# A change to a kernel

A Trainium2 kernel in Tile for eight cores. Each change is traced through the code before it is run; then its result is given, and at the end why.

## The inputs

From the reference program:

~~~python
D_MODEL = 1024
BATCH = 1
SEQ = 512
DEPTH = 2
GRID_W = 64
N_MIXERS = 2
NA_HEADS = 16
NA_HEAD_DIM = D_MODEL // NA_HEADS
NA_ROWS_MAX = 8
NA_KW = 16
NA_QB = 16
NA_KC = NA_QB + NA_KW
NEG_INF = -1e30
RW_HEAD = 64
RW_HEADS = D_MODEL // RW_HEAD
RW_DECAY_LORA = max(32, int(round(1.8 * D_MODEL ** 0.5 / 32)) * 32)
RW_ICLR_LORA = max(32, int(round(1.8 * D_MODEL ** 0.5 / 32)) * 32)
RW_GATE_LORA = max(32, int(round(0.6 * D_MODEL ** 0.8 / 32)) * 32)
RW_GN_EPS = 64e-5
D_FF = 2816
LN_EPS = 1e-5
DN_ALPHA = (2 * DEPTH) ** 0.25
DN_BETA = (8 * DEPTH) ** -0.25
kernel_name = "hybrid_natten_rwkv7_macaron_deepnorm"
_drawn_inputs = setup_float32
def setup_float32(seed: int = 0) -> dict:
    key = jax.random.key(0)
    ks = iter(jax.random.split(key, 32))
    D, F = D_MODEL, D_FF
    n_a = (DEPTH + 1) // 2
    n_b = DEPTH // 2
    nrm = lambda shape, s: jax.random.normal(next(ks), shape, jnp.float32) * s
    return {
        'x': nrm((BATCH, SEQ, D), 1.0),
        'ffn_w_in': nrm((DEPTH, 2, D, 2 * F), D ** -0.5),
        'ffn_w_out': nrm((DEPTH, 2, F, D), F ** -0.5 * DN_BETA),
        'ln_g': 1.0 + nrm((DEPTH, 3, D), 0.02),
        'ln_b': nrm((DEPTH, 3, D), 0.02),
        'na_w_qkv': nrm((n_a, D, 3 * D), D ** -0.5),
        'na_b_qkv': nrm((n_a, 3 * D), 0.02),
        'na_rpb': nrm((n_a, NA_HEADS, 2 * NA_ROWS_MAX - 1, 2 * NA_KW - 1), 0.02),
        'na_w_o': nrm((n_a, D, D), D ** -0.5 * DN_BETA),
        'na_b_o': nrm((n_a, D), 0.02),
        'rw_mix': jax.random.uniform(next(ks), (n_b, 6, D), jnp.float32),
        'rw_w_rkv': nrm((n_b, 3, D, D), D ** -0.5),
        'rw_w0': jax.random.uniform(next(ks), (n_b, 2, D), jnp.float32, -6.0, 0.0),
        'rw_w1': nrm((n_b, 2, D, RW_DECAY_LORA), D ** -0.5),
        'rw_w2': nrm((n_b, 2, RW_DECAY_LORA, D), 0.5 * RW_DECAY_LORA ** -0.5),
        'rw_a0': nrm((n_b, 2, D), 0.1),
        'rw_a1': nrm((n_b, 2, D, RW_ICLR_LORA), D ** -0.5),
        'rw_a2': nrm((n_b, 2, RW_ICLR_LORA, D), 0.5 * RW_ICLR_LORA ** -0.5),
        'rw_g1': nrm((n_b, D, RW_GATE_LORA), D ** -0.5),
        'rw_g2': nrm((n_b, RW_GATE_LORA, D), RW_GATE_LORA ** -0.5),
        'rw_k_k': 0.85 + nrm((n_b, D), 0.02),
        'rw_k_a': 1.0 + nrm((n_b, D), 0.02),
        'rw_r_k': nrm((n_b, RW_HEADS, RW_HEAD), 0.1),
        'rw_lnx_g': 1.0 + nrm((n_b, D), 0.02),
        'rw_lnx_b': nrm((n_b, D), 0.02),
        'rw_w_out': nrm((n_b, D, D), D ** -0.5 * DN_BETA),
    }
def setup_float32(seed=0):
    import zlib
    import numpy as np
    out = dict(_drawn_inputs(seed))
    spreads = {}
    factors = {'na_b_qkv': 6.971,
     'na_rpb': 33.338,
     'na_b_o': 3.519,
     'rw_w1': 8.0,
     'rw_w2': 8.0,
     'rw_a0': 7.185,
     'rw_k_k': 64.0,
     'rw_k_a': 8.0,
     'rw_lnx_g': 28.653,
     'rw_lnx_b': 27.211}
    for name, (base, spread) in spreads.items():
        noise = np.random.default_rng([zlib.crc32(name.encode()), seed]).standard_normal(out[name].shape)
        drawn = base * np.exp(spread * noise) if base else spread * noise
        out[name] = __import__('jax').numpy.asarray(drawn.astype(out[name].dtype))
    for name, factor in factors.items():
        out[name] = (out[name] * factor).astype(out[name].dtype)
    return out
def setup_inputs():
    return {k: jnp.asarray(v).astype(jnp.bfloat16) for k, v in setup_float32(0).items()}
~~~

## The kernel

This version passes the check below. Parts that the changes do not touch are left out, as marked.

~~~python
import math
from concourse import mybir
import concourse.bass as bass
BF = mybir.dt.bfloat16
F32 = mybir.dt.float32
ACT = mybir.ActivationFunctionType
ALU = mybir.AluOpType
AX = mybir.AxisListType
C8 = ("core_a", "core_b", "hbm")
G8 = [list(range(8))]
ALPHA = 4 ** 0.25
LN_EPS = 1e-5
GN_EPS = 64e-5
DECAY_C = math.exp(-0.5)
# ... lines 15 to 32 left out
def kernel(tc, ins, outs):
    nc = tc.nc
    out = outs[0]
    pid = nc.partition_id()
# ... lines 37 to 42 left out
    ):
        def bank(dt=F32, n=512):
            return pp.tile([128, n], dt, tag="ps", name="ps")
        flip = [0]
        def evac(o, i, eng=None):
            if eng is None:
                eng = "av"[flip[0] % 2]
                flip[0] += 1
            if eng == "v":
                nc.vector.tensor_copy(o, i)
            else:
                nc.scalar.copy(o, i)
        def open_pool(name, bufs):
            g = tc.sbuf_pool(name=name, bufs=bufs, reuse_waits="tile")
# ... lines 57 to 60 left out
        def after_(i, after, why="order"):
            if after is not None:
                tc.add_manual_dep(i.ins, after.ins.name, SYNC, reason=why)
            return i
        def dma(o, i, after=None):
            return after_(nc.sync.dma_start(out=o, in_=i), after, "load order")
        wz = cp.tile([128, 512], BF, name="wz")
        nc.vector.memset(wz[:], 0.0)
        def warm(n, src=None):
            ps = bank()
            src = wz[:] if src is None else src
            for _ in range(n):
                nc.tensor.matmul(ps[:, 0:src.shape[-1]], wz[:, 0:128], src, start=True, stop=True)
# ... lines 74 to 78 left out
        ident = cp.tile([128, 128], BF, name="ident")
        nc.gpsimd.tensor_copy(ident[:], ident_f[:])
        w_in, w_out = {}, {}
        def load_win(l, s, after=None):
# ... lines 83 to 89 left out
        def load_wout(l, s, after=None):
# ... lines 91 to 95 left out
        xin_pool = tc.sbuf_pool(name="xinp", bufs=1, reuse_waits="tile")
# ... lines 97 to 118 left out
        rpb_d = nc.dram_tensor("rpb_pad", [1008], BF)
# ... lines 120 to 130 left out
        xg = [new_xg(0), new_xg(1)]
# ... lines 132 to 149 left out
        vf = cp.tile([128, 9], F32, name="vf")
# ... lines 151 to 160 left out
        def rsqrt(v, shape, pool, nm):
            I32 = mybir.dt.int32
            y = pool.tile(shape, F32, name=nm + "y", tag=nm + "y")
            t = pool.tile(shape, F32, name=nm + "t", tag=nm + "t")
            nc.vector.tensor_scalar(y[:].bitcast(I32), v[:].bitcast(I32), -0.5, float(0x5F3759DF), op0=ALU.mult, op1=ALU.add)
            for _ in range(2):
                nc.vector.tensor_tensor(t[:], y[:], y[:], ALU.mult)
                nc.vector.scalar_tensor_tensor(t[:], t[:], -0.5, v[:], op0=ALU.mult, op1=ALU.mult)
                nc.vector.scalar_tensor_tensor(y[:], t[:], 1.5, y[:], op0=ALU.add, op1=ALU.mult)
            return y
# ... lines 171 to 180 left out
        def ln_b_(l, s, state, h, xbf):
            T = 32
# ... lines 183 to 206 left out
        def all_gather(dst, src):
            with tc.collective(replica_groups=G8, shared_outs=[dst], sems=1) as cc:
                inc = cc.remote_dma_broadcast_einops(dst, src, remote_sem=cc.sems[0], repeat="R p f -> S p R f")
                cc.wait_inc(cc.sems[0], inc, acquire=[dst])
        def all_to_all(dst, src):
            with tc.collective(replica_groups=G8, shared_outs=[dst], sems=1) as cc:
                inc = cc.remote_dma_broadcast_einops(dst, src, remote_sem=cc.sems[0], rearrange="R p S f -> S p R f")
                cc.wait_inc(cc.sems[0], inc, acquire=[dst])
# ... lines 215 to 222 left out
        marks = {}
        class Ffn:
# ... lines 225 to 259 left out
            def s2(self, h):
                wo, hT = w_out[self.l, self.s], self.hT[h]
                part = fp.tile([128, 8, 8, 32], BF, name="part", tag="part")
                for jp in range(4):
# ... lines 264 to 269 left out
                    evac(part[:, :, jp * 2:jp * 2 + 2, :].rearrange("p s j t -> p j s t"),
                         ps[:].rearrange("p (j s t) -> p j s t", j=2, s=8))
                self.recv[h] = fp.tile([128, 8, 256], BF, name="recv", tag="recv")
                all_to_all(self.recv[h][:], part[:].rearrange("p s j t -> p s (j t)"))
            def s3a(self, h):
                zp = bank()
                for r in range(8):
                    i = nc.tensor.matmul(zp[:, 0:256], i025[:], self.recv[h][:, r, :], start=(r == 0), stop=(r == 7))
                    marks.setdefault(("sum", self.l, self.s, h), i)
                self.st[h] = ln_a(zp[:, 0:256].rearrange("p (j t) -> p j t", j=8), h)
            def s3b(self, h):
                l, s = self.l, self.s
                xbf = fp.tile([128, 8, 32], BF, name="xbf", tag="xbf") if (l, s) != (1, 0) else own[:, h]
                upd = ln_b(l, 0 if s == 0 else 2, self.st[h], h, xbf[:])
                if self.final is None:
# ... lines 285 to 299 stand in the diff
                for r in range(8):
                    i = nc.tensor.matmul(zp[:, j * 32:(j + 1) * 32], wmat[:, r, j * 128:(j + 1) * 128], orv[:, r, :],
                                         start=(r == 0), stop=(r == 7))
                    marks.setdefault(mark, i)
            return ln_a(zp[:, 0:256].rearrange("p (j t) -> p j t", j=8), h)
        def own_b(l, st, h):
            xbf = fp.tile([128, 8, 32], BF, name="xbf", tag="xbf")
            upd = ln_b(l, 1, st, h, xbf[:])
            x = gather_x(h, xbf[:].rearrange("p j t -> p (j t)"))
            upd()
            return x
# ... lines 311 to 319 left out
        def att_loads():
            dma(rpb_row[:, 32:32 + 930], ins["na_rpb"].rearrange("a h r c -> a (h r c)"))
            dma(rpb_d[:].rearrange("(o n) -> o n", o=1), rpb_row[:])
            for hf in range(2):
                t = at1.tile([128, 296], BF, name=f"rpbx{hf}")
                for h in range(2):
                    base = 32 + h * 465 + (4 - hf * 4) * 31 - 16
                    src = bass.AP(tensor=rpb_d, offset=base, ap=[[31, 4], [1, 16], [1, 272]])
                    dma(t[h * 64:h * 64 + 64, 0:272], src)
                rpb_x.append(t)
        def att_masks():
# ... lines 331 to 347 left out
            for n in range(4):
                qs = at1.tile([128, 1], F32, name=f"qs{n}")
# ... lines 350 to 357 left out
        def att_bias():
            for n in range(4):
                off = KC0[n] - 16 * n + 16
                for hf in range(2):
                    src = bass.AP(tensor=rpb_x[hf][:].tensor, offset=rpb_x[hf][:, off:off + 1].offset, ap=[list(rpb_x[hf][:].ap[0]), [31, 8], [1, 32]])
                    after_(nc.vector.tensor_tensor(bt[:, hf, n], src, msk[:, n:n + 1, :].to_broadcast([128, 8, 32]), ALU.add), marks["sum", 0, 0, 1])
# ... lines 364 to 389 left out
        def att_core(op1, ap):
# ... lines 391 to 418 left out
            orv = op1.tile([128, 2, 8, 32], BF, name="orv")
            opss = []
            for t in range(4):
# ... lines 422 to 440 left out
                if np_ == 1:
                    ob = ap.tile([128, 256], BF, name="ob", tag="ob")
# ... lines 443 to 446 left out
        def to_channels(tok, pool, nm, n):
            w = pool.tile([128, n, 2, 64], BF, name=nm + "w", tag=nm + "w")
            nc.vector.tensor_copy(w[:], tok.rearrange("p (i h o) -> p i h o", h=2, o=1).to_broadcast([128, n, 2, 64]))
            ps = bank()
            for i in range(n):
                nc.tensor.matmul(ps[:, i * 128:(i + 1) * 128], w[:, i].rearrange("p h c -> p (h c)"), ident[:], start=True, stop=True)
            return ps
        def mm_heads(o, lhsT, rhs, first=True):
            for e in HS:
                nc.tensor.matmul(o(e), lhsT(e), rhs(e), start=first, stop=True, skip_group_check=not first)
        def zero_bank():
            ps = bank()
            nc.tensor.matmul(ps[:], ident[:], zeros[:], start=True, stop=True, skip_group_check=True)
            return ps
        def c8(t):
            return t[:].rearrange("p (c t) -> p c t", t=64)
        def rwkv(f10, xbf_own, op1):
            pg1, pre = open_pool("rwpre", 1)
# ... lines 465 to 486 stand in the diff
                    nc.tensor.matmul(acc[u][:, h * 256:(h + 1) * 256].rearrange("p (r t) -> p r t", r=8), w[:, u, j, :], src[h][:, :, j, :],
                                     start=False, stop=True, skip_group_check=True)
            for u in (1, 0, 2):
                acc[u] = zero_bank()
            for u in (1, 0, 2):
                x_part(u, xg, w_rkv, 0)
                if u == 1:
# ... lines 494 to 530 stand in the diff
                nc.tensor.matmul(nps[:, i * 2:i * 2 + 2], ksq[:, i * 128:(i + 1) * 128], hsel[:], start=True, stop=True)
# ... lines 532 to 562 stand in the diff
            Lx = [[op1.tile([128, 8, 64], BF, name=f"L{z}{q}") for q in range(2)] for z in range(2)]
            Ltx = [[op1.tile([128, 8, 64], BF, name=f"Lt{z}{q}") for q in range(2)] for z in range(2)]
            Xx = [[op1.tile([128, 8, 64], BF, name=f"X{z}{q}") for q in range(2)] for z in range(2)]
            Dt = op1.tile([128, 2, 8], F32, name="Dt")
            kz = [pre.tile([128, 512], BF, name=f"kz{z}") for z in range(2)]
            Ep = [pre.tile([128, 8, 66], BF, name=f"Ep{z}") for z in range(2)]
            En = [pre.tile([128, 8, 66], BF, name=f"En{z}") for z in range(2)]
# ... lines 570 to 663 stand in the diff
            ig1, inv = open_pool("rwinv", 1)
            ig2, ap = open_pool("rwinv2", 2)
            gh = [inv.tile([128, 8, 2, 64], BF, name=f"gh{z}") for z in range(2)]
            qT = [inv.tile([128, 512], BF, name=f"qT{z}") for z in range(2)]
# ... lines 668 to 700 stand in the diff
                    c = k if z == 0 else 7 - k
                    cs = slice(c * 64, (c + 1) * 64)
                    if k < 7:
# ... lines 704 to 745 stand in the diff
        for u in range(3):
            dma(w_qkv[:, :, u, :], ins["na_w_qkv"][0, :, bass.ds(pid * 128 + u * 1024, 128)].rearrange("(j p) n -> p j n", p=128))
        nc.gpsimd.memset(qbd[:], 0.0)
        x_half(0)
        att_masks()
        rwp = wp
        w_rkv = rwp.tile([128, 3, 8, 128], BF, name="wrkv")
        lw = rwp.tile([128, 8, 416], BF, name="lw")
        rkv2 = rwp.tile([128, 3, 8, 128], BF, name="wrkv2")
        lw2 = rwp.tile([128, 8, 416], BF, name="lw2")
        w2z = rwp.tile([128, 2, 128], BF, name="w2z")
        a2z = rwp.tile([128, 2, 128], BF, name="a2z")
        g2 = rwp.tile([128, 2, 128], BF, name="g2")
        mixh = rwp.tile([128, 6, 8], BF, name="mixh")
        def load_rkv(after):
# ... lines 761 to 783 left out
        for u, mi in ((1, 2), (0, 0), (2, 3)):
            fills += mix_w(w_rkv[:, u], rkv2[:, u], mi, 128)
        for c0, cn, mi in ((0, 128, 1), (128, 128, 4), (256, 160, 5)):
            fills += mix_w(lw[:, :, c0:c0 + cn], lw2[:, :, c0:c0 + cn], mi, cn)
        hself = rwp.tile([128, 2], F32, name="hself")
        hsel = rwp.tile([128, 2], BF, name="hsel")
        hsel64 = rwp.tile([128, 2], BF, name="hsel64")
        vh = rwp.tile([128, 4], F32, name="vh")
        ka = rwp.tile([128, 2], F32, name="ka")
        bdf = rwp.tile([128, 128], F32, name="bdf")
        bd1 = rwp.tile([128, 128], BF, name="bd1")
        bd64 = rwp.tile([128, 128], BF, name="bd64")
        bdrk = rwp.tile([128, 128], BF, name="bdrk")
        mk = rwp.tile([128, 2, 2, 64], BF, name="mk")
        mkl = rwp.tile([128, 2, 64], BF, name="mkl")
# ... lines 799 to 804 stand in the diff
            nc.gpsimd.memset(w2z[:], 0.0)
            nc.gpsimd.memset(a2z[:], 0.0)
            nc.gpsimd.tensor_scalar(mixh[:].rearrange('p m j -> p (m j)'), mxf[:, 0:48], 1.0, None, op0=ALU.mult)
            nc.gpsimd.memset(hself[:], 0.0)
# ... lines 809 to 811 left out
            nc.gpsimd.tensor_scalar(hsel64[:], hself[:], 1.0 / 64, None, op0=ALU.mult)
            nc.gpsimd.tensor_scalar(vh[:], vf[:, 0:4], 0.5, None, op0=ALU.mult)
            nc.gpsimd.tensor_scalar(ka[:, 0:1], vf[:, 5:6], 0.5, None, op0=ALU.mult)
            nc.gpsimd.tensor_scalar(ka[:, 1:2], vf[:, 5:6], -0.5, 1.0, op0=ALU.mult, op1=ALU.add)
# ... lines 816 to 819 left out
            nc.gpsimd.tensor_scalar(bd64[:], bdf[:], 1.0 / 64, None, op0=ALU.mult)
            nc.gpsimd.tensor_scalar(bdrk[:], bdf[:], vf[:, 6:7], None, op0=ALU.mult)
            mf = rwp.tile([128, 128], BF, name="mf")
            for z in range(2):
                sg = 1 if z == 0 else -1
                for q in range(3):
# ... lines 826 to 829 left out
                        nc.gpsimd.affine_select(mf[:], bd1[:], pattern=[[-sg, 128]], compare_op=ALU.is_ge, fill=0.0,
                                                base=-1, channel_multiplier=sg)
                    for e in HS:
                        nc.gpsimd.tensor_copy(mk[e, z, q, :] if q < 2 else mkl[e, z, :], mf[e, e])
# ... lines 834 to 839 stand in the diff
            nc.gpsimd.memset(zeros[:], 0.0)
        def setup_b():
            nc.gpsimd.tensor_copy(bqf[:], mxf[:, 56:59])
            nc.gpsimd.tensor_scalar(bqf[:, 0:1], bqf[:, 0:1], 0.125, None, op0=ALU.mult)
            nc.gpsimd.tensor_scalar(lnb2[:], mxf[:, 48:56], 1.0 / ALPHA, None, op0=ALU.mult)
            nc.gpsimd.tensor_tensor(lnb2[:], lnb2[:], lnf[:, 1, 0, 0, :], ALU.add)
        f = Ffn(0, 0)
        f.s1_first(xg[0])
        x_half(1)
        f.s2(0)
        f.s1(1, xg[1], (0, 1))
# ... lines 851 to 853 left out
        f.s1(1, xg[1], (2,))
# ... lines 855 to 871 left out
        orv = att_core(at1, at2)
        sts = [own_a(w_o, orv[:, h], h, ("own0", h)) for h in range(2)]
        load_win(1, 0, marks["own0", 0])
        xs = [own_b(0, sts[h], h) for h in range(2)]
# ... lines 876 to 892 left out
        rw_wo = wp.tile([128, 8, 1024], BF, name="rw_wo", tag="wo", bufs=1)
# ... lines 894 to 905 left out
        g.s1(1, f.xs[1], (2,))
        rwo(1, marks["sum", 1, 0, 0])
# ... lines 908 to 910 left out
        xs = rwkv(g, own, q1)
# ... lines 912 to 914 left out
        f.s1(0, xs[0])
        f.s2(0)
        f.s1(1, xs[1], (0, 1))
        f.s3a(0)
        f.s1(1, xs[1], (2,))
# ... lines 920 to 925 stand in the diff
~~~

## The check

Each version is built for the chip and then run in the instruction-level simulator with its race detector on. The run must end, and the outputs must be finite and agree with the reference within bounds. A version can fail by a data race, a semaphore race, a deadlock, NaN or inf, wrong values, a read of memory that it has not written, or a refusal by the build. The simulator fills memory that was never written with NaN and refuses most reads of bytes that still belong to an earlier tile. Tile gives a tile its slot at its first write; tiles of one tag take their slots in the order in which the code first writes them, while other ready work may be reordered; a deadlock over slots is found when the kernel is built.

## Change 1, to the kernel above

~~~diff
--- before.py
+++ after.py
@@ -285,15 +285,18 @@
                     self.xs[h] = gather_x(h, xbf[:].rearrange("p j t -> p (j t)"))
                     upd()
                     return
-                ps = bank(BF, 1024)
-                for j in range(8):
-                    nc.tensor.transpose(ps[0:32, j * 128:(j + 1) * 128], xbf[:, j, :], ident[:])
+                self.xs[h] = xbf
+            def s4(self, h, after=None):
+                xbf = self.xs[h]
                 ot = self.final.tile([32, 1024], BF, name="ot", tag="ot", bufs=2)
-                nc.scalar.copy(ot[:, 0:512], ps[0:32, 0:512])
-                nc.vector.tensor_copy(ot[:, 512:1024], ps[0:32, 512:1024])
+                for q in range(2):
+                    ps = bank(BF, 1024)
+                    for j in range(4):
+                        nc.tensor.transpose(ps[0:32, j * 128:(j + 1) * 128], xbf[:, q * 4 + j, :], ident[:])
+                    evac(ot[:, q * 512:(q + 1) * 512], ps[0:32, 0:512], "va"[q])
                 og = self.final.tile([32, 8, 1024], BF, name="og", tag="og", bufs=2)
                 all_gather(og[:], ot[:])
-                nc.sync.dma_start(out=out[0, h * 256:(h + 1) * 256, :].rearrange("(r t) d -> t r d", r=8), in_=og[:])
+                dma(out[0, h * 256:(h + 1) * 256, :].rearrange("(r t) d -> t r d", r=8), og[:], after)
         def own_a(wmat, orv, h, mark=None):
             zp = bank()
             for j in range(8):
@@ -465,22 +468,33 @@
             xg = f10.xs
             xx = [fp.tile([128, 8, 8, 32], BF, name=f"xx{h}", tag="recv") for h in range(2)]
             ss = [fp.tile([128, 8, 8, 32], BF, name=f"ss{h}", tag="part") for h in range(2)]
-            def shift(h):
+            e31 = pre.tile([128, 17, 8], BF, name="e31")
+            e0 = pre.tile([128, 17, 8], BF, name="e0")
+            nc.gpsimd.memset(e31[:, 0, :], 0.0)
+            nc.gpsimd.memset(e0[:, 16, :], 0.0)
+            xxo = pre.tile([128, 2, 8, 32], BF, name="xxo")
+            def edges(h):
+                nc.vector.tensor_copy(e31[:, h * 8 + 1:h * 8 + 9, :], xg[h][:, :, :, 31])
+                nc.vector.tensor_copy(e0[:, h * 8:h * 8 + 8, :], xg[h][:, :, :, 0])
+            def own_shift():
+                nc.vector.tensor_tensor(xxo[:, :, :, 1:31], xbf_own[:, :, :, 0:30], xbf_own[:, :, :, 2:32], ALU.add)
+                return
+            def own_edges():
+                for h in range(2):
+                    nc.vector.tensor_tensor(xxo[:, h, :, 0], xbf_own[:, h, :, 1], e31[:, bass.ds(pid + 8 * h, 1), :].rearrange("p o j -> p (o j)"), ALU.add)
+                    nc.vector.tensor_tensor(xxo[:, h, :, 31], xbf_own[:, h, :, 30], e0[:, bass.ds(pid + 8 * h + 1, 1), :].rearrange("p o j -> p (o j)"), ALU.add)
+                nc.vector.scalar_tensor_tensor(xxo[:], xxo[:], 0.5, xbf_own[:], op0=ALU.mult, op1=ALU.subtract)
+            def shift_in(h):
                 x, s = xg[h], ss[h]
                 nc.vector.tensor_tensor(s[:, 0:6, :, 1:31], x[:, 0:6, :, 0:30], x[:, 0:6, :, 2:32], ALU.add)
                 nc.gpsimd.tensor_tensor(s[:, 6:8, :, 1:31], x[:, 6:8, :, 0:30], x[:, 6:8, :, 2:32], ALU.add)
-                nc.vector.tensor_tensor(s[:, 1:8, :, 0], x[:, 0:7, :, 31], x[:, 1:8, :, 1], ALU.add)
-                nc.vector.tensor_tensor(s[:, 0:7, :, 31], x[:, 0:7, :, 30], x[:, 1:8, :, 0], ALU.add)
-                if h == 0:
-                    nc.vector.tensor_copy(s[:, 0, :, 0], x[:, 0, :, 1])
-                    nc.vector.scalar_tensor_tensor(xx[0][:, 0:7], s[:, 0:7], 0.5, x[:, 0:7], op0=ALU.mult, op1=ALU.subtract)
-                else:
-                    nc.vector.tensor_tensor(ss[0][:, 7, :, 31], xg[0][:, 7, :, 30], x[:, 0, :, 0], ALU.add)
-                    nc.vector.tensor_tensor(s[:, 0, :, 0], xg[0][:, 7, :, 31], x[:, 0, :, 1], ALU.add)
-                    nc.vector.tensor_copy(s[:, 7, :, 31], x[:, 7, :, 30])
-                    nc.vector.scalar_tensor_tensor(xx[0][:, 7], ss[0][:, 7], 0.5, xg[0][:, 7], op0=ALU.mult, op1=ALU.subtract)
-                    nc.vector.scalar_tensor_tensor(xx[1][:], s[:], 0.5, x[:], op0=ALU.mult, op1=ALU.subtract)
-            shift(0)
+                nc.vector.tensor_tensor(s[:, :, :, 0], e31[:, h * 8:h * 8 + 8, :], x[:, :, :, 1], ALU.add)
+            def shift_out(h):
+                x, s = xg[h], ss[h]
+                nc.vector.tensor_tensor(s[:, :, :, 31], x[:, :, :, 30], e0[:, h * 8 + 1:h * 8 + 9, :], ALU.add)
+                for q in range(2):
+                    qs = slice(q * 4, q * 4 + 4)
+                    nc.vector.scalar_tensor_tensor(xx[h][:, :, qs], s[:, :, qs], 0.5, x[:, :, qs], op0=ALU.mult, op1=ALU.subtract)
             acc = {}
             def x_part(u, src, w, h):
                 for j in range(8):
@@ -494,37 +508,46 @@
                     f10.s3a(1)
                 elif u == 0:
                     f10.s3b(1)
-            shift(1)
-            xxo = pre.tile([128, 2, 8, 32], BF, name="xxo")
-            for h in range(2):
-                nc.gpsimd.tensor_copy(xxo[:, h], xx[h][:, bass.ds(pid, 1)].rearrange("p o j t -> p (o j) t"))
-            for u in (1, 0, 2):
-                x_part(u, xg, w_rkv, 1)
             hp = bank()
-            for m in range(4):
-                mn = 128 if m < 3 else 32
-                o = hp[0:mn, m * 64:(m + 1) * 64].rearrange("p (h t) -> p h t", h=2)
-                for j in range(8):
-                    nc.tensor.matmul(o, lw[:, j, m * 128:m * 128 + mn], xbf_own[:, :, j, :], start=(j == 0), stop=False)
-                for j in range(8):
-                    nc.tensor.matmul(o, lw2[:, j, m * 128:m * 128 + mn], xxo[:, :, j, :], start=False, stop=(j == 7))
+            def lora1(w, src, first):
+                for m in range(4):
+                    mn = 128 if m < 3 else 32
+                    o = hp[0:mn, m * 64:(m + 1) * 64].rearrange("p (h t) -> p h t", h=2)
+                    for j in range(8):
+                        nc.tensor.matmul(o, w[:, j, m * 128:m * 128 + mn], src[:, :, j, :], start=False, stop=True, skip_group_check=True)
+            nc.tensor.matmul(hp[:], ident[:], zeros[:], start=True, stop=True, skip_group_check=True)
+            lora1(lw, xbf_own, True)
+            own_shift()
+            edges(0)
+            shift_in(0)
+            warm(12, xbf_own[:].rearrange("p h j t -> p (h j t)"))
+            edges(1)
+            own_edges()
+            lora1(lw2, xxo, False)
             hid = pre.tile([128, 4, 64], BF, name="hid")
             nc.gpsimd.memset(hid[:, 3, :], 0.0)
+            sgt = pre.tile([128, 2, 64], F32, name="sgt")
             nc.scalar.activation(hid[:, 0, :], hp[:, 0:64], ACT.Tanh)
-            nc.vector.tensor_copy(hid[:, 1, :], hp[:, 64:128])
-            sgt = pre.tile([128, 2, 64], F32, name="sgt")
             nc.scalar.activation(sgt[:, 0, :], hp[:, 128:192], ACT.Tanh, scale=0.5)
             nc.scalar.activation(sgt[0:32, 1, :], hp[0:32, 192:256], ACT.Tanh, scale=0.5)
+            nc.scalar.copy(hid[:, 1, :], hp[:, 64:128])
             nc.vector.tensor_scalar(hid[:, 2, :], sgt[:, 0, :], 0.5, 0.5, op0=ALU.mult, op1=ALU.add)
             nc.vector.tensor_scalar(hid[0:32, 3, :], sgt[0:32, 1, :], 0.5, 0.5, op0=ALU.mult, op1=ALU.add)
             ha = pre.tile([128, 8, 4, 2, 32], BF, name="ha")
             all_gather(ha[:].rearrange("p r m h t -> p r (m h t)"), hid[:].rearrange("p m t -> p (m t)"))
             hv = ha[:].rearrange("p r m h t -> p m h r t")
+            shift_out(0)
+            shift_in(1)
+            shift_out(1)
+            x_part(1, xg, w_rkv, 1)
+            for h in range(2):
+                x_part(1, xx, rkv2, h)
+            x_part(0, xg, w_rkv, 1)
             kb = pre.tile([128, 512], BF, name="kb")
             ksq = pre.tile([128, 512], BF, name="ksq")
-            for h in range(2):
-                x_part(1, xx, rkv2, h)
             nc.scalar.activation(ksq[:], acc[1][:], ACT.Square, scale=vf[:, 4:5])
+            kks = pre.tile([128, 512], F32, name="kks", tag="kks")
+            nc.scalar.activation(kks[:], acc[1][:], ACT.Identity, scale=nkk[:, 0:1])
             nc.scalar.copy(kb[:], acc[1][:])
             nps = bank()
             for i in range(4):
@@ -532,31 +555,41 @@
             sn = pre.tile([128, 8], F32, name="sn")
             nc.vector.tensor_scalar(sn[:], nps[:, 0:8], 1e-24, None, op0=ALU.max)
             rn8 = rsqrt(sn, [128, 8], pre, "kkn")
-            for u in (0, 2):
-                for h in range(2):
-                    x_part(u, xx, rkv2, h)
+            lam = [pre.tile([128, 512], F32, name=f"lam{z}", tag=f"lam{z}") for z in range(2)]
+            cum = [pre.tile([128, 512], F32, name=f"cum{z}") for z in range(2)]
+            ta = [pre.tile([128, 512], BF, name=f"ta{z}") for z in range(2)]
+            for z in range(2):
+                ps = bank()
+                nc.tensor.matmul(ps[:].rearrange("p (h r t) -> p h r t", h=2, r=8), w2z[:, z, :], hv[:, 0], start=True, stop=True)
+                nc.scalar.activation(lam[z][:], ps[:], ACT.Tanh, bias=vh[:, z:z + 1], scale=0.5)
+                nc.vector.tensor_scalar(lam[z][:], lam[z][:], 1.0, -0.5 * DECAY_C, op0=ALU.add, op1=ALU.mult)
             rn = to_channels(rn8[:], pre, "rn", 4)
+            for z in range(2):
+                ps = bank()
+                nc.tensor.matmul(ps[:].rearrange("p (h r t) -> p h r t", h=2, r=8), a2z[:, z, :], hv[:, 1], start=True, stop=True)
+                nc.scalar.activation(ta[z][:], ps[:], ACT.Tanh, bias=vh[:, 2 + z:3 + z], scale=0.5)
             kkn = pre.tile([128, 512], BF, name="kkn")
             kkh = pre.tile([128, 512], BF, name="kkh")
-            kks = pre.tile([128, 512], F32, name="kks", tag="kks")
-            nc.scalar.activation(kks[:], acc[1][:], ACT.Identity, scale=nkk[:, 0:1])
-            nc.vector.tensor_tensor(kkn[:], kks[:], rn[:], ALU.mult)
-            nc.vector.tensor_scalar(kkh[:], kkn[:], -0.5, None, op0=ALU.mult)
-            rb = pre.tile([128, 512], BF, name="rb")
-            nc.scalar.copy(rb[:], acc[0][:])
-            vb = pre.tile([128, 512], BF, name="vb")
-            nc.scalar.copy(vb[:], acc[2][:])
-            def tr64(src):
+            for h in range(2):
+                x_part(0, xx, rkv2, h)
+            x_part(2, xg, w_rkv, 1)
+            for h in range(2):
+                x_part(2, xx, rkv2, h)
+            def tr64(src, rhs=None):
+                if rhs is not None:
+                    ps = bank()
+                    for c in range(8):
+                        mm_heads(lambda e: ps[e, c * 64:(c + 1) * 64], lambda e: src[e, c, :], lambda e: rhs[e, e])
+                    return c8(ps)
                 tp = bank(BF, 1024)
                 for c in range(8):
                     for e in HS:
                         nc.tensor.transpose(tp[e, c * 64:(c + 1) * 64], src[e, c, :], ident[e, e])
                 return tp[:, 0:512].rearrange("p (c d) -> p c d", c=8)
-            vt = op1.tile([128, 8, 64], BF, name="vt")
-            evac(vt[:], tr64(c8(vb)), "v")
             ar = [op1.tile([128, 8, 2, 64], BF, name=f"ar{z}") for z in range(2)]
             bk = [op1.tile([128, 2, 8, 64], BF, name=f"bk{z}") for z in range(2)]
-            sc = [op1.tile([128, 2, 8, 2, 64], BF, name=f"sc{z}") for z in range(2)]
+            Rb = [op1.tile([128, 8, 64], BF, name=f"Rb{z}") for z in range(2)]
+            Mk = [op1.tile([128, 8, 2, 64], BF, name=f"Mk{z}") for z in range(2)]
             yx = [op1.tile([128, 8, 2, 64], BF, name=f"yx{z}") for z in range(2)]
             bt_ = [op1.tile([128, 8, 64], BF, name=f"btok{z}") for z in range(2)]
             kt_ = [op1.tile([128, 8, 64], BF, name=f"ktok{z}") for z in range(2)]
@@ -570,94 +603,101 @@
             for z in range(2):
                 nc.gpsimd.memset(Ep[z][:, :, 0:1], 1.0)
                 nc.gpsimd.memset(En[z][:, :, 0:1], 1.0)
-            lam = [pre.tile([128, 512], F32, name=f"lam{z}", tag=f"lam{z}") for z in range(2)]
-            cum = [pre.tile([128, 512], F32, name=f"cum{z}") for z in range(2)]
-            ta = [pre.tile([128, 512], BF, name=f"ta{z}") for z in range(2)]
-            for z in range(2):
+            lo, hi = slice(0, 64), slice(1, 65)
+            a_d = [Ep[0][:, :, lo], En[1][:, :, hi]]
+            r_d = [Ep[0][:, :, hi], En[1][:, :, lo]]
+            b_d = [En[0][:, :, hi], Ep[1][:, :, lo]]
+            nc.vector.tensor_tensor_scan(cum[0][:], cmask[:].rearrange("p c t -> p (c t)"), lam[0][:], 0.0, op0=ALU.mult, op1=ALU.add)
+            nc.vector.tensor_tensor(kkn[:], kks[:], rn[:], ALU.mult)
+            nc.vector.tensor_scalar(kkh[:], kkn[:], -0.5, None, op0=ALU.mult)
+            for z in range(2):
+                if z == 1:
+                    nc.vector.tensor_tensor_scan(cum[1][:], cmask[:].rearrange("p c t -> p (c t)"), lam[1][:], 0.0, op0=ALU.mult, op1=ALU.add)
+                for t, sgn in ((Ep[z], 1.0), (En[z], -1.0)) if z == 0 else ((En[z], -1.0), (Ep[z], 1.0)):
+                    nc.scalar.activation(t[:, :, 1:65], c8(cum[z]), ACT.Exp, scale=sgn)
+                ba = pre.tile([128, 512], BF, name=f"ba{z}")
+                nc.vector.scalar_tensor_tensor(ba[:], ta[z][:], 1.0, kkh[:], op0=ALU.add, op1=ALU.mult)
+                nc.vector.tensor_tensor(ar[z][:, :, 0, :], c8(kkn), a_d[z], ALU.mult)
+                nc.vector.tensor_tensor(bk[z][:, 0], c8(ba), b_d[z], ALU.mult)
                 ps = bank()
-                nc.tensor.matmul(ps[:].rearrange("p (h r t) -> p h r t", h=2, r=8), w2z[:, z, :], hv[:, 0], start=True, stop=True)
-                nc.scalar.activation(lam[z][:], ps[:], ACT.Tanh, bias=vh[:, z:z + 1], scale=0.5)
-                nc.vector.tensor_scalar(lam[z][:], lam[z][:], 1.0, -0.5 * DECAY_C, op0=ALU.add, op1=ALU.mult)
-                nc.vector.tensor_tensor_scan(cum[z][:], cmask[:].rearrange("p c t -> p (c t)"), lam[z][:], 0.0, op0=ALU.mult, op1=ALU.add)
+                for c in range(8):
+                    mm_heads(lambda e: ps[e, c * 64:(c + 1) * 64], lambda e: ar[z][e, c, 0, :], lambda e: bk[z][e, 0, c, :])
+                nc.vector.tensor_tensor(Lx[z][0][:], c8(ps), mkl[:, z:z + 1, :].to_broadcast([128, 8, 64]), ALU.mult)
                 ps = bank()
-                nc.tensor.matmul(ps[:].rearrange("p (h r t) -> p h r t", h=2, r=8), a2z[:, z, :], hv[:, 1], start=True, stop=True)
-                nc.scalar.activation(ta[z][:], ps[:], ACT.Tanh, bias=vh[:, 2 + z:3 + z], scale=0.5)
+                for c in range(8):
+                    mm_heads(lambda e: ps[e, c * 64:(c + 1) * 64], lambda e: bk[z][e, 0, c, :], lambda e: ar[z][e, c, 0, :])
+                nc.vector.tensor_tensor(Ltx[z][0][:], c8(ps), mk[:, z, 0:1, :].to_broadcast([128, 8, 64]), ALU.mult)
+                nc.gpsimd.tensor_tensor(Xx[z][0][:], Ltx[z][0][:], idc[:].rearrange("p (o t) -> p o t", o=1).to_broadcast([128, 8, 64]), ALU.add)
+            for lev in range(5):
+                a, b = lev % 2, (lev + 1) % 2
+                for z in range(2):
+                    Lc, Lt = Lx[z][a], Ltx[z][a]
+                    p1 = bank()
+                    for c in range(8):
+                        mm_heads(lambda e: p1[e, c * 64:(c + 1) * 64], lambda e: Lt[e, c, :], lambda e: Lc[e, c, :])
+                    evac(Lx[z][b][:], c8(p1), "a")
+                    if lev < 4:
+                        p2 = bank()
+                        for c in range(8):
+                            mm_heads(lambda e: p2[e, c * 64:(c + 1) * 64], lambda e: Lc[e, c, :], lambda e: Lt[e, c, :])
+                        evac(Ltx[z][b][:], c8(p2), "av"[z])
+                for z in range(2):
+                    p3 = bank()
+                    for c in range(8):
+                        mm_heads(lambda e: p3[e, c * 64:(c + 1) * 64], lambda e: Lx[z][b][e, c, :], lambda e: Xx[z][a][e, c, :])
+                    nc.vector.tensor_tensor(Xx[z][b][:], c8(p3), Xx[z][a][:], ALU.add)
+            rb = pre.tile([128, 512], BF, name="rb")
+            nc.scalar.copy(rb[:], acc[0][:])
+            vb = pre.tile([128, 512], BF, name="vb")
+            nc.scalar.copy(vb[:], acc[2][:])
+            vt = op1.tile([128, 8, 64], BF, name="vt")
+            evac(vt[:], tr64(c8(vb), cen), "a")
+            for z in range(2):
+                nc.scalar.activation(Dt[:, z, :].rearrange("p (c o) -> p c o", o=1), c8(cum[z])[:, :, 63:64], ACT.Exp)
+                fz = pre.tile([128, 512], BF, name=f"fz{z}")
+                nc.vector.tensor_scalar(fz[:], ta[z][:], ka[:, 0:1], ka[:, 1:2], op0=ALU.mult, op1=ALU.add)
+                nc.vector.tensor_tensor(kz[z][:], fz[:], kb[:], ALU.mult)
+                nc.vector.tensor_tensor(bk[z][:, 1], c8(kz[z]), b_d[z], ALU.mult)
+                nc.vector.tensor_tensor(ar[z][:, :, 1, :], c8(rb), r_d[z], ALU.mult)
+                for cc in range(2):
+                    ps = bank()
+                    for c in range(4):
+                        mm_heads(lambda e: ps[e, c * 128:(c + 1) * 128], lambda e: bk[z][e, 1, cc * 4 + c, :],
+                                 lambda e: ar[z][e, cc * 4 + c].rearrange("p a t -> p (a t)"))
+                    nc.vector.tensor_tensor(Mk[z][:, cc * 4:cc * 4 + 4].rearrange("p c a t -> p c (a t)"),
+                                            ps[:].rearrange("p (c t) -> p c t", c=4),
+                                            mk[:, z:z + 1].rearrange("p o a t -> p o (a t)").to_broadcast([128, 4, 128]), ALU.mult)
+                evac(yx[z][:, :, 1, :], tr64(ar[z][:, :, 0, :]), "a")
+                ps = bank()
+                for c in range(8):
+                    mm_heads(lambda e: ps[e, c * 64:(c + 1) * 64], lambda e: Mk[z][e, c, 0, :], lambda e: vt[e, c, :])
+                evac(yx[z][:, :, 0, :], c8(ps), "a")
+                ps = bank()
+                for c in range(8):
+                    mm_heads(lambda e: ps[e, c * 64:(c + 1) * 64], lambda e: bk[z][e, 0, c, :], lambda e: ar[z][e, c, 1, :])
+                nc.vector.tensor_tensor(Rb[z][:], c8(ps), mk[:, z, 1:2, :].to_broadcast([128, 8, 64]), ALU.mult)
+                evac(bt_[z][:], tr64(bk[z][:, 0]), "v")
+                evac(kt_[z][:], tr64(bk[z][:, 1]), "a")
+            rks = pre.tile([128, 512], BF, name="rks")
+            nc.gpsimd.tensor_tensor(rks[:], kz[0][:], kz[1][:], ALU.add)
+            nc.gpsimd.tensor_tensor(rks[:], rks[:], rb[:], ALU.mult)
             gps = bank()
             gv = gps[:].rearrange("p (h r t) -> p h r t", h=2, r=8)
             nc.tensor.matmul(gv, g2[:, 0, :], hv[:, 2], start=True, stop=False)
             nc.tensor.matmul(gv, g2[0:32, 1, :], hv[0:32, 3], start=False, stop=True)
             gb = pre.tile([128, 512], BF, name="gb")
             ga = op1.tile([128, 512], BF, name="ga")
-            for z in range(2):
-                nc.scalar.activation(Ep[z][:, :, 1:65], c8(cum[z]), ACT.Exp)
-                nc.scalar.activation(En[z][:, :, 1:65], c8(cum[z]), ACT.Exp, scale=-1.0)
-                nc.scalar.activation(Dt[:, z, :].rearrange("p (c o) -> p c o", o=1), c8(cum[z])[:, :, 63:64], ACT.Exp)
-                fz = pre.tile([128, 512], BF, name=f"fz{z}")
-                nc.vector.tensor_scalar(fz[:], ta[z][:], ka[:, 0:1], ka[:, 1:2], op0=ALU.mult, op1=ALU.add)
-                nc.vector.tensor_tensor(kz[z][:], fz[:], kb[:], ALU.mult)
-                ba = pre.tile([128, 512], BF, name=f"ba{z}")
-                nc.vector.scalar_tensor_tensor(ba[:], ta[z][:], 1.0, kkh[:], op0=ALU.add, op1=ALU.mult)
-                lo, hi = slice(0, 64), slice(1, 65)
-                a_d, r_d, b_d = (Ep[0][:, :, lo], Ep[0][:, :, hi], En[0][:, :, hi]) if z == 0 else (En[1][:, :, hi], En[1][:, :, lo], Ep[1][:, :, lo])
-                nc.vector.tensor_tensor(ar[z][:, :, 0, :], c8(kkn), a_d, ALU.mult)
-                nc.vector.tensor_tensor(bk[z][:, 0], c8(ba), b_d, ALU.mult)
-                nc.vector.tensor_tensor(ar[z][:, :, 1, :], c8(rb), r_d, ALU.mult)
-                nc.vector.tensor_tensor(bk[z][:, 1], c8(kz[z]), b_d, ALU.mult)
-                ps = bank()
-                for c in range(8):
-                    mm_heads(lambda e: ps[e, c * 64:(c + 1) * 64], lambda e: ar[z][e, c, 0, :], lambda e: bk[z][e, 0, c, :])
-                nc.vector.tensor_tensor(Lx[z][0][:], c8(ps), mkl[:, z:z + 1, :].to_broadcast([128, 8, 64]), ALU.mult)
-                for kind in range(2):
-                    for cc in range(2):
-                        ps = bank()
-                        for c in range(4):
-                            mm_heads(lambda e: ps[e, c * 128:(c + 1) * 128], lambda e: bk[z][e, kind, cc * 4 + c, :],
-                                     lambda e: ar[z][e, cc * 4 + c].rearrange("p a t -> p (a t)"))
-                        nc.vector.tensor_tensor(sc[z][:, kind, cc * 4:cc * 4 + 4].rearrange("p c a t -> p c (a t)"),
-                                                ps[:].rearrange("p (c t) -> p c t", c=4),
-                                                mk[:, z:z + 1].rearrange("p o a t -> p o (a t)").to_broadcast([128, 4, 128]), ALU.mult)
-                nc.gpsimd.tensor_tensor(Xx[z][0][:], sc[z][:, 0, :, 0, :], idc[:].rearrange("p (o t) -> p o t", o=1).to_broadcast([128, 8, 64]), ALU.add)
-                evac(yx[z][:, :, 1, :], tr64(ar[z][:, :, 0, :]), "a")
-                evac(bt_[z][:], tr64(bk[z][:, 0]), "a")
-                evac(kt_[z][:], tr64(bk[z][:, 1]), "a")
-                ps = bank()
-                for c in range(8):
-                    mm_heads(lambda e: ps[e, c * 64:(c + 1) * 64], lambda e: sc[z][e, 1, c, 0, :], lambda e: vt[e, c, :])
-                evac(yx[z][:, :, 0, :], c8(ps), "a")
-            rks = pre.tile([128, 512], BF, name="rks")
-            nc.gpsimd.tensor_tensor(rks[:], kz[0][:], kz[1][:], ALU.add)
-            nc.gpsimd.tensor_tensor(rks[:], rks[:], rb[:], ALU.mult)
-            for lev in range(5):
-                a, b = lev % 2, (lev + 1) % 2
-                for z in range(2):
-                    Lc = Lx[z][a]
-                    Lt = (lambda e, c: sc[z][e, 0, c, 0, :]) if lev == 0 else (lambda e, c: Ltx[z][a][e, c, :])
-                    p1 = bank()
-                    for c in range(8):
-                        mm_heads(lambda e: p1[e, c * 64:(c + 1) * 64], lambda e: Lt(e, c), lambda e: Lc[e, c, :])
-                    evac(Lx[z][b][:], c8(p1), "a")
-                    if lev < 4:
-                        p2 = bank()
-                        for c in range(8):
-                            mm_heads(lambda e: p2[e, c * 64:(c + 1) * 64], lambda e: Lc[e, c, :], lambda e: Lt(e, c))
-                        evac(Ltx[z][b][:], c8(p2), "av"[z])
-                for z in range(2):
-                    p3 = bank()
-                    for c in range(8):
-                        mm_heads(lambda e: p3[e, c * 64:(c + 1) * 64], lambda e: Lx[z][b][e, c, :], lambda e: Xx[z][a][e, c, :])
-                    nc.vector.tensor_tensor(Xx[z][b][:], c8(p3), Xx[z][a][:], ALU.add)
-                if lev == 0:
-                    bps = bank()
-                    marks["inv"] = nc.tensor.matmul(bps[:], bdrk[:], rks[:], start=True, stop=True)
-                    bon = pre.tile([128, 512], F32, name="bon", tag="lam0")
-                    gbb = op1.tile([128, 512], F32, name="gbb")
-                    nc.scalar.copy(gb[:], gps[:])
-                    nc.gpsimd.tensor_scalar(ga[:], gb[:], vf[:, 7:8], None, op0=ALU.mult)
-                    bsb = pre.tile([128, 512], F32, name="bsb", tag="kks")
-                    nc.scalar.copy(bsb[:], bps[:])
-                    nc.gpsimd.tensor_tensor(bon[:], bsb[:], vb[:], ALU.mult)
-                    nc.gpsimd.tensor_scalar(bon[:], bon[:], vf[:, 8:9], None, op0=ALU.add)
-                    nc.gpsimd.tensor_tensor(gbb[:], bon[:], gb[:], ALU.mult)
+            nc.scalar.copy(gb[:], gps[:])
+            nc.gpsimd.tensor_scalar(ga[:], gb[:], vf[:, 7:8], None, op0=ALU.mult)
+            bps = bank()
+            marks["inv"] = nc.tensor.matmul(bps[:], bdrk[:], rks[:], start=True, stop=True)
+            bon = pre.tile([128, 512], F32, name="bon", tag="lam0")
+            gbb = op1.tile([128, 512], F32, name="gbb")
+            bsb = pre.tile([128, 512], F32, name="bsb", tag="kks")
+            nc.scalar.copy(bsb[:], bps[:])
+            nc.gpsimd.tensor_tensor(bon[:], bsb[:], vb[:], ALU.mult)
+            nc.gpsimd.tensor_scalar(bon[:], bon[:], vf[:, 8:9], None, op0=ALU.add)
+            nc.gpsimd.tensor_tensor(gbb[:], bon[:], gb[:], ALU.mult)
             load_win(1, 1, marks["inv"])
             load_wout(1, 1, marks["inv"])
             close_pool(pg1)
@@ -668,33 +708,34 @@
             ph = [inv.tile([128, 8, 64], BF, name=f"phi{z}") for z in range(2)]
             zb = {}
             for z in range(2):
+                zb[z] = zero_bank()
+                for c in range(8):
+                    mm_heads(lambda e: zb[z][e, c * 64:(c + 1) * 64], lambda e: kt_[z][e, c, :], lambda e: vt[e, c, :], first=False)
+            yp = zero_bank()
+            for z in range(2):
+                for c in range(8):
+                    mm_heads(lambda e: yp[e, c * 64:(c + 1) * 64], lambda e: vt[e, c, :], lambda e: Mk[z][e, c, 1, :], first=False)
+            for z in range(2):
                 for cc in range(2):
                     ps = bank()
                     for c in range(4):
                         mm_heads(lambda e: ps[e, c * 128:(c + 1) * 128], lambda e: Xx[z][1][e, cc * 4 + c, :],
                                  lambda e: yx[z][e, cc * 4 + c].rearrange("p a c -> p (a c)"))
                     evac(gh[z][:, cc * 4:cc * 4 + 4].rearrange("p c a d -> p (c a d)"), ps[:], "av"[cc])
+            for z in range(2):
                 ps = bank()
                 nc.tensor.matmul(ps[:].rearrange("p (c d) -> p c d", d=64), ident[:], idr[:], start=True, stop=True, skip_group_check=True)
                 for c in range(8):
                     mm_heads(lambda e: ps[e, c * 64:(c + 1) * 64], lambda e: gh[z][e, c, 1, :], lambda e: bt_[z][e, c, :], first=False)
                 evac(ph[z][:], c8(ps), "a")
-                zb[z] = zero_bank()
                 for c in range(8):
-                    o = lambda e: zb[z][e, c * 64:(c + 1) * 64]
-                    mm_heads(o, lambda e: bt_[z][e, c, :], lambda e: gh[z][e, c, 0, :], first=False)
-                    mm_heads(o, lambda e: kt_[z][e, c, :], lambda e: vt[e, c, :], first=False)
+                    mm_heads(lambda e: zb[z][e, c * 64:(c + 1) * 64], lambda e: bt_[z][e, c, :], lambda e: gh[z][e, c, 0, :], first=False)
+            for z in range(2):
                 ps = bank()
                 nc.tensor.matmul(ps[:].rearrange("p (c t) -> p c t", c=8), ident[:], ar[z][:, :, 1, :], start=True, stop=True, skip_group_check=True)
                 for c in range(8):
-                    mm_heads(lambda e: ps[e, c * 64:(c + 1) * 64], lambda e: gh[z][e, c, 1, :], lambda e: sc[z][e, 0, c, 1, :], first=False)
-                evac(qT[z][:], ps[:], "v")
-            yp = zero_bank()
-            for c in range(8):
-                for z in range(2):
-                    o = lambda e: yp[e, c * 64:(c + 1) * 64]
-                    mm_heads(o, lambda e: gh[z][e, c, 0, :], lambda e: sc[z][e, 0, c, 1, :], first=False)
-                    mm_heads(o, lambda e: vt[e, c, :], lambda e: sc[z][e, 1, c, 1, :], first=False)
+                    mm_heads(lambda e: ps[e, c * 64:(c + 1) * 64], lambda e: gh[z][e, c, 1, :], lambda e: Rb[z][e, c, :], first=False)
+                evac(qT[z][:], ps[:], "a")
             Z = {}
             for k in range(8):
                 for z in range(2):
@@ -704,42 +745,42 @@
                         o = zb[z][:, cs]
                         if k > 0:
                             mm_heads(lambda e: zb[z][e, cs], lambda e: ph[z][e, c, :], lambda e: Z[z][e, :], first=False)
-                        zn = ap.tile([128, 64], BF, name=f"Z{z}", tag=f"Z{z}")
+                        zn = ap.tile([128, 64], BF, name=f"Z{z}", tag=f"Z{z}", bufs=8)
                         d = Dt[:, 0, c:c + 1] if z == 0 else Dt[:, 1, c - 1:c]
                         nc.vector.tensor_scalar(zn[:], o, d, None, op0=ALU.mult)
                     if k > 0:
                         mm_heads(lambda e: yp[e, cs], lambda e: Z[z][e, :], lambda e: qT[z][e, cs], first=False)
+                    mm_heads(lambda e: yp[e, cs], lambda e: gh[z][e, c, 0, :], lambda e: Rb[z][e, c, :], first=False)
                     Z[z] = zn
             orv = op1.tile([128, 2, 8, 32], BF, name="orv2")
+            y2 = inv.tile([128, 512], BF, name="y2")
+            st = bank()
+            for h in range(2):
+                nc.scalar.activation(y2[:, h * 256:(h + 1) * 256], yp[:, h * 256:(h + 1) * 256], ACT.Square)
+                for i in (2 * h, 2 * h + 1):
+                    nc.tensor.matmul(st[:, i * 2:i * 2 + 2], y2[:, i * 128:(i + 1) * 128], hsel64[:], start=True, stop=True)
+            warm(12, y2[:])
+            v = inv.tile([128, 8], F32, name="gv")
+            nc.vector.tensor_scalar(v[:], st[:, 0:8], GN_EPS, None, op0=ALU.add)
+            rr = rsqrt(v, [128, 8], inv, "gn")
+            yg = inv.tile([128, 512], F32, name="yg")
+            nc.vector.tensor_tensor(yg[:], yp[:], ga[:], ALU.mult)
+            rs_c = to_channels(rr[:], inv, "grs", 4)
+            ob = inv.tile([128, 2, 8, 32], BF, name="ob2")
             for h in range(2):
                 sl = slice(h * 256, (h + 1) * 256)
-                yb = ap.tile([128, 256], BF, name="yb", tag="yb")
-                nc.scalar.copy(yb[:], yp[:, sl])
-                mp = bank()
-                nc.tensor.matmul(mp[:, 0:256], bd64[:], yb[:], start=True, stop=True)
-                mus = ap.tile([128, 256], F32, name="mus", tag="mus")
-                nc.scalar.copy(mus[:], mp[:, 0:256])
-                yc = ap.tile([128, 256], F32, name="yc", tag="yc")
-                nc.vector.tensor_tensor(yc[:], yp[:, sl], mus[:], ALU.subtract)
-                y2 = ap.tile([128, 256], BF, name="y2", tag="y2")
-                nc.scalar.activation(y2[:], yc[:], ACT.Square)
-                st = bank()
-                for i in range(2):
-                    nc.tensor.matmul(st[:, i * 2:i * 2 + 2], y2[:, i * 128:(i + 1) * 128], hsel64[:], start=True, stop=True)
-                nc.gpsimd.tensor_tensor(yc[:], yc[:], ga[:, sl], ALU.mult)
-                v = ap.tile([128, 4], F32, name="gv", tag="gv")
-                nc.vector.tensor_scalar(v[:], st[:, 0:4], GN_EPS, None, op0=ALU.add)
-                rr = rsqrt(v, [128, 4], ap, "gn")
-                rs_c = to_channels(rr[:], ap, "grs", 2)
-                nc.vector.tensor_tensor(yc[:], yc[:], rs_c[:, 0:256], ALU.mult)
-                ob = ap.tile([128, 256], BF, name="ob2", tag="ob")
-                nc.vector.tensor_tensor(ob[:], yc[:], gbb[:, sl], ALU.add)
-                all_to_all(orv[:, h], ob[:].rearrange("p (s t) -> p s t", s=8))
+                nc.vector.tensor_tensor(yg[:, sl], yg[:, sl], rs_c[:, sl], ALU.mult)
+                nc.vector.tensor_tensor(ob[:, h].rearrange("p s t -> p (s t)"), yg[:, sl], gbb[:, sl], ALU.add)
+                all_to_all(orv[:, h], ob[:, h])
             close_pool(ig2)
             close_pool(ig1)
-            sts = [own_a(rw_wo, orv[:, h], h) for h in range(2)]
-            xs = [own_b(1, sts[h], h) for h in range(2)]
-            warm(14, sts[1][1][:].rearrange("p j a t -> p (j a t)"))
+            xs = []
+            sts = []
+            for h in range(2):
+                sts.append(own_a(rw_wo, orv[:, h], h))
+            for h in range(2):
+                xs.append(own_b(1, sts[h], h))
+            warm(10, sts[1][1][:].rearrange("p j a t -> p (j a t)"))
             return xs
         att_loads()
         w_qkv = at1.tile([128, 8, 3, 128], BF, name="wqkv")
@@ -799,6 +840,7 @@
         idc = rwp.tile([128, 64], BF, name="idc")
         idr = rwp.tile([128, 8, 64], BF, name="idr")
         nkk = rwp.tile([128, 1], F32, name="nkk")
+        cen = rwp.tile([128, 128], BF, name="cen")
         cmask = rwp.tile([128, 8, 64], BF, name="cmask")
         zeros = rwp.tile([128, 512], BF, name="zeros")
         def rwkv_consts():
@@ -834,6 +876,7 @@
             for e in HS:
                 nc.gpsimd.tensor_copy(idc[e, :], ident[e, e])
             nc.gpsimd.tensor_copy(idr[:], idc[:].rearrange("p (o t) -> p o t", o=1).to_broadcast([128, 8, 64]))
+            nc.gpsimd.tensor_tensor(cen[:], ident[:], bd64[:], ALU.subtract)
             nc.gpsimd.tensor_scalar(nkk[:], vf[:, 4:5], -1.0, None, op0=ALU.mult)
             nc.gpsimd.memset(cmask[:], 1.0)
             nc.gpsimd.memset(cmask[:, :, 0:1], 0.0)
@@ -920,6 +963,8 @@
         f.s3b(0)
         f.s2(1)
         f.s3a(1)
+        f.s4(0, marks["sum", 1, 1, 1])
         f.s3b(1)
+        f.s4(1)
         close_pool(fg)
         close_pool(fpg)
~~~

### Trace

1. Hunks in order.
 - s3b/s4: `s3b` stores `self.xs[h] = xbf`; new `s4` transposes through two banks into `ot`, gathers into `og`, and stores with an `after`.
 - Shift: new `e31`, `e0` [128,17,8] in `pre`, where `xxo` is now allocated earlier; `edges`, `own_shift`, `own_edges`, `shift_in`, `shift_out`.
 - LoRA: `hp` zero-filled, then accumulated in two passes. `lam`/`ta` are computed earlier; the `acc[0]` and `acc[2]` reads come later.
 - `sc` is replaced by `Ltx[z][0]`, `Rb`, `Mk`; `tr64` gains `rhs`; `vt` uses `cen`.
 - Tail: `zb`/`yp` fills are reordered, `Z` gets bufs=8, and group norm runs on one [128,512] without the mean.
 - `cen` is allocated and filled; two `s4` calls are added.

2. Shift indices. The token block is b = 8h + r, 32 tokens each. `edges(h)` puts token 31 of block b in `e31[b+1]` (h=0: 1..8, h=1: 9..16) and token 0 in `e0[b]` (0..7, 8..15). The memsets fill `e31[0]` and `e0[16]`, so all 17 entries of both are written. `own_edges` reads `e31[pid+8h]`, the last token of block b-1, and `e0[pid+8h+1]`, the first of block b+1. For pid=0, h=0 that is `e31[0]`=0 and `e0[1]`; for pid=7, h=1 it is `e31[15]` and `e0[16]`=0. The maximum index is 16 of 17. The removed code copied `x[:,0,:,1]` alone at the start, which is the same zero neighbour.

3. Is any edge read before it is written? `shift_in(0)` reads `e31[0..7]` after `edges(0)`. `shift_out(0)` reads `e0[1..8]`, where `e0[8]` comes from `edges(1)`, called before `own_edges`. `shift_in(1)` reads `e31[8..15]`; `e31[8]` is from `edges(0)`. `shift_out(1)` reads 9..16. Columns 1..30 of `ss` come from VectorE for blocks 0:6 and GpSimd for 6:8, column 0 in `shift_in`, column 31 in `shift_out`: complete before the two `scalar_tensor_tensor` halves. `xg[1]` and `own[:,1]` are set by `f10.s3b(1)` inside the u loop, ahead of `edges(1)` and `lora1(lw, ...)`.

4. The dynamic read moves from GpSimd to VectorE: `e31[:, bass.ds(pid + 8 * h, 1), :]`, giving [128,8] after the rearrange. Operands are SBUF, partition start 0, three tensors of equal shape. `pid` is a value already used by GpSimd and the sync queue; nothing printed ties it to those engines.

5. `hp` accumulation. One matmul with start=True covers 128 partitions x 512 columns with zeros, then every `lora1` matmul is start=False. The Trainium skill's PSUM page states that first_mm clears bits over the bank and quadrants written, and that later matmuls add where the bit is set. All bits are set by the zero matmul, so both passes add; m=3 writes rows 0:32, columns 192:256. No later start=True touches that bank while it is live, since `warm` takes another bank. `hid` slots 0..3 are all written, slot 3 by memset and rows 0:32.

6. Does holding `acc[0]` and `acc[2]` through the inversion starve PSUM? `acc[1]` frees after `ksq`, `kks`, `kb`. With 8 banks, two held, `rn` one until `kkn`, the inversion needs p1, p2, p3, each freed by its own evacuation that depends on no later bank. Slots come from a free pool, not a fixed rotation. `rb` and `vb` copies depend only on finished matmuls, so no cycle appears. Later `zb[0]`, `zb[1]`, `yp` hold three, and one more at a time suffices.

7. Shared tags. `kks` is last read in the `kkn` multiply, before `bsb` (tag "kks") is written. `lam[0]` is last read by its scan, before `bon` (tag "lam0"). `ss`/`xx` are first written in order 0, 1, after `s3a(1)` has read `recv[1]`. No inverted order.

8. Algebra of the scores. Old `sc[0,c,0]` was B^T A under `mk[z,0]`; now `Ltx[z][0]`. Old `sc[0,c,1]` is `Rb` under `mk[z,1]`. Old `sc[1]` is `Mk` under both. `a_d`, `r_d`, `b_d` match the old triples for z=0 and z=1. Level 0 reads index 0, writes 1; level 4 reads 0, writes `Xx[z][1]`, the one `gh` uses. Columns 0 of `Ep`/`En` are memset; slices stop at 65. `ar` r-part and `bk` k-part are written before `Mk`, `Rb`, `kt_`.

9. Dropped mean subtraction: is it wrong values? `tr64(c8(vb), cen)` computes v^T (I - 1/64) per 64-channel head, since `cen = ident - bd64` and 63/64, -1/64 are exact in bf16. Every term of `yp` (`vt` with `Mk`, `gh` slot 0, `Z`) is linear in `vt` along the value channel, so y is centred up to rounding. The bonus still uses uncentred `vb`. The mean of y squared is then the variance. `cen` is filled on GpSimd in `rwkv_consts` after `bd64`, before the `nkk` fill that the kernel also uses.

10. `yp` sum. `vt`/`Mk` is added for all c and z before the loop; `gh`/`Rb` is added once per k, and c = k or 7-k covers all 8; `Z`/`qT` for k=1..7. Same terms. `zb` gets `kt_` then `bt_` terms before the loop. `d` for z=1 uses c-1 ≥ 0 as k<7.

11. Tail. ScalarE squares `yp` while VectorE multiplies `yp`: the skill's PSUM page makes even two reads collide. Tile serializes same-bank accesses of two engines. Each VectorE instruction has one PSUM tensor. `st` columns i*2+h match `to_channels` with n=4. `ob[:, h]` is [128,8,32], matching `all_to_all`; writes to half 1 are disjoint from the read of half 0.

12. Pools. `op1` loses 8 KiB of `sc` and gains 6 KiB; `pre` gains under 0.6 KiB; `cen` 256 B. `inv` gains about 5 KiB while `ap` drops about 8 KiB and adds 1.5 KiB for `Z`. Every phase shrinks. After `close_pool(pg1)` only `op1`, `inv` and constant tiles are read.

13. `s4`. `marks["sum",1,1,1]` is set in `s3a(1)`, just before `s4(0)`. `xbf` of h=0 is read by `s4(0)` ahead of the next "xbf" write in `s3b(1)`, so even one slot suffices. Eight transposes fill both halves of `ot`; the `og` store waits on the gather. Every core issues the collectives in the same order.

14. Weighing: no fault followed. The riskiest new access is the register-indexed VectorE read of `e31`/`e0`, closed by the 17 fully written entries and a maximum index of 16; next is centring through `cen`, closed by linearity. The forecast is that the version runs and agrees.

Verdict before the run: it passes the check (chance of passing: 84 in 100).

### Result

The version passed the check.

## Why change 1 passed

A near version read memory that it had not written, or went out of bounds:

~~~text
concourse.bass_interp.WorkerFailure: Worker process crashed during simulation: 1 (exit code 1), 2 (exit code 1), 3 (exit code 1), 4 (exit code 1), 5 (exit code 1), 6 (exit code 1), 7 (exit code 1), 8 (exit code 1)
Worker 1 raised RuntimeError: Attempt to read data for sbuf tensor xxo_1851 (id: 229) accessed memory that's potentially conflicting with
- ob_914 (line 445, id: 141)
(The other workers' errors are in this exception's `raised`, and on stderr.)
~~~

From that version to this one:

~~~diff
--- before.py
+++ after.py
@@ -521,5 +521,5 @@
             edges(0)
             shift_in(0)
-            warm(12, xxo[:].rearrange("p h j t -> p (h j t)"))
+            warm(12, xbf_own[:].rearrange("p h j t -> p (h j t)"))
             edges(1)
             own_edges()
~~~

The easiest break was the padding matmul between `own_shift()` and `own_edges()`. At that point `xxo` is only partly written: `own_shift` fills token columns 1 to 30. Columns 0 and 31 come later from `own_edges`, which needs `edges(1)` first. Those two columns are 2 x 8 x 2 = 32 of the 512 elements in each partition.

The line that keeps it right is `warm(12, xbf_own[:].rearrange("p h j t -> p (h j t)"))`. Its source is `own`, whose halves the two `s3b` calls produce as `xbf`. `lora1(lw, xbf_own, True)` already reads all of it.

The near version differs only in that line: it read all of `xxo`. Its message names a read of `xxo` over bytes that may conflict with `ob`, most likely the attention tile `ob` that held the space before. Tile orders a read after earlier writes to that tile; it cannot wait for `own_edges`, which the code issues after the read. The deciding rule is the check's: most reads of bytes that still belong to an earlier tile are refused, this matmul's read of `xxo` among them. `lora1(lw2, xxo, False)` is safe because it follows `own_edges()`.

The warm results land in a bank that nothing reads, so on a chip the near version would probably only multiply stale bytes; not run.

The trace in hindsight. The forecast was right, but no step asked whether the new `warm` source was complete; step 5 says only that "`warm` takes another bank". Step 3 came closest, placing `own[:,1]` ahead of `lora1(lw, ...)`, and it covered `e31`, `e0` and `ss` but not the columns of `xxo`.

Step 12 is false at "Every phase shrinks": `cen` lives in `rwp = wp`, so the attention phase, whose own tiles are unchanged, grows by 128 x 2 = 256 bytes per partition. Its last sentence is also false as written: after `close_pool(pg1)` the loop reads the `Z` tiles, which are in `ap`; what holds is that no tile of `pre` is read there.

Step 4 left the register-indexed VectorE read open on engine choice, and step 6 took the bank count from left-out lines. The pass shows that the build accepted the read and found no deadlock over the banks.

To carry over. When a change inserts filler matmuls between the partial writes of a tile, list which columns of the filler's source are written at that line, even though its result is discarded.
